# A change to a kernel

A Trainium2 kernel in Tile. Each change is traced through the code before it is run; then its result is given, and at the end why.

## The inputs

From the reference program:

~~~python
D_MODEL = 1024
BATCH = 1
SEQ = 256
DEPTH = 2
CTX_LEN = 256
GRID_W = 64
ROPE_DIM = 32
ROPE_BASE = 10000.0
DA_HEADS = 6
DA_QK = ROPE_DIM
DA_V = 2 * DA_QK
NA_HEADS = 6
NA_DIM = 64
NA_KH = 8
NA_KW = 16
MLA_HEADS = 4
MLA_Q_RANK = 256
MLA_KV_RANK = 128
MLA_NOPE = 64
MLA_ROPE = ROPE_DIM
MLA_V = 64
MIX_WIDTH = DA_HEADS * DA_V + NA_HEADS * NA_DIM + MLA_HEADS * MLA_V
SPLITS = (DA_HEADS * 2 * DA_QK, DA_HEADS * 2 * DA_QK, DA_HEADS * DA_V,
          NA_HEADS * NA_DIM, NA_HEADS * NA_DIM, NA_HEADS * NA_DIM,
          MLA_Q_RANK, MLA_KV_RANK, MLA_ROPE)
W_IN_COLS = sum(SPLITS)
SPLIT_POINTS = tuple(int(v) for v in np.cumsum(SPLITS)[:-1])
DA_SCALE = DA_QK ** -0.5
NA_SCALE = NA_DIM ** -0.5
MLA_SCALE = (MLA_NOPE + MLA_ROPE) ** -0.5
D_FF = 2816
CONV_W = 3
Q_BLOCK = 128
LN_EPS = 1e-6
NEG_INF = -1e30
DEEPNORM_ALPHA = (2 * DEPTH) ** 0.25
DEEPNORM_BETA = (8 * DEPTH) ** -0.25
kernel_name = "hybrid_diffmla_natten_convffn_dit"
~~~

The reference program's inputs, by name, type and shape:

~~~text
x: float32 [1, 256, 1024]
c: float32 [1, 1024]
ctx: float32 [1, 256, 1024]
c_ctx: float32 [1024]
w_ada: float32 [2, 1024, 6144]
b_ada: float32 [2, 6144]
w_in: float32 [2, 1024, 2720]
lam_q1: float32 [2, 32]
lam_k1: float32 [2, 32]
lam_q2: float32 [2, 32]
lam_k2: float32 [2, 32]
diff_norm_w: float32 [2, 64]
na_rpb: float32 [2, 6, 15, 31]
mla_q_norm_w: float32 [2, 256]
mla_kv_norm_w: float32 [2, 128]
w_uq: float32 [2, 256, 384]
w_ukv: float32 [2, 128, 512]
w_out: float32 [2, 1024, 1024]
ln1_g: float32 [2, 1024]
ln1_b: float32 [2, 1024]
w_up: float32 [2, 1024, 5632]
conv_w: float32 [2, 3, 5632]
conv_b: float32 [2, 5632]
w_down: float32 [2, 2816, 1024]
ln2_g: float32 [2, 1024]
ln2_b: float32 [2, 1024]
~~~

## The kernel

This version passes the check below. Parts that the changes do not touch are left out, as marked.

~~~python
import math
from contextlib import ExitStack
import numpy as np
import concourse.bass as bass
import concourse.tile as tile
from concourse import mybir
F32 = mybir.dt.float32
F32R = mybir.dt.float32r
AF = mybir.ActivationFunctionType
ALU = mybir.AluOpType
AX = mybir.AxisListType
PSUM = bass.MemoryType.PSUM
L = 2
D = 1024
KD = 8
SEQ = 256
GRID_W = 64
D_FF = 2816
NFF = 22
HA, HB, HC = 6, 6, 4
EPS = 1e-6
ALPHA = (2 * L) ** 0.25
A_SCALE = 32 ** -0.5
B_SCALE = 64 ** -0.5
C_SCALE = 96 ** -0.5
NEG = -1e30
CTX, LAT = slice(0, 256), slice(256, 512)
ROT = [16 * (i // 16) + (i % 16 + 8) % 16 for i in range(32)]
CORE = (("qf",), ("vm",), ("sq",), ("pT",), ("rpb",), ("p1",), ("rot",),
        ("cosk", "sink", "bones", "ones", "m01", "mneg"), ("st", "stq", "stk"), ("p0",), ("vt",))
ORDERS = ("v0 ck cq v1 mk aq0 mq ak1 bq2 C1 ak0 aq1 C0 aq2 A0 bk1 ak2 A1 bk2 bq1 A2 bk0 bq0 v2 B2 B0 W3 B1 W0 W1",
          "cq v0 ck v1 mq aq1 mk aq2 ak0 ak1 C0 aq0 C1 ak2 f A1 bq0 bk1 A0 bk0 bk2 bq1 A2 bq2 v2 B0 B1 W3 W1 B2 W0")
EARLY = (0, 4)
PF = 3
DP = (2, 1)
RX = 4
RING = 8
XB = (2, 2, 2, 3)
HMB = (2, 2, 3, 2)
PRE = ((0, 1),)
EF = (12, 13, 14)
NMOD = (1, 0, 5, 1, 5)
DEFER = ((2, 4), (1, 3))
class Slices:
    def __init__(self, ap, ring):
        self.ap, self.ring = ap, ring
    def raw(self, n):
        self.ring.append(self.ring.pop(0))
        return self.ring[-1]
    def tile(self, shape, dt, tag=None, name=None, bufs=1):
        o = {"ac0": 0, "ac1": 1024, "bada": 2048}[tag]
        return self.ap[:, o:o + shape[1]]
class Pools:
    def __init__(self, groups):
        self.groups = groups
    def tile(self, shape, dt, tag=None, name=None, bufs=1):
        key = tag or name
        for pl, keys in self.groups:
            if key in keys:
                return pl.tile(shape, dt, tag=key, name=name, bufs=bufs)
        raise KeyError(key)
def build(nc, tc, st, I, out):
    P = 128
    def pool(stack, name, side="left"):
        return stack.enter_context(tc.tile_pool(name=name, bufs=1, side=side, reuse_waits="tile"))
    const = pool(st, "const")
    sm = st.enter_context(tc.tile_pool(name="sm", bufs=8))
# ... lines 68 to 70 left out
    ps = st.enter_context(tc.tile_pool(name="ps", bufs=1, space=PSUM))
    dp = st.enter_context(tc.tile_pool(name="dp", bufs=1, space=bass.MemoryType.DRAM))
    V, S, G, T = nc.vector, nc.scalar, nc.gpsimd, nc.tensor
    def bank(tag, bufs):
        return ps.tile([P, 512], F32, tag=tag, name=tag, bufs=bufs)
    def acc():
        return bank("acc", 3)
    def adap():
        return bank("ada", 1)
    def scp():
        return bank("sc", 2)
    def tpp():
        return bank("tp", 2)
    def load(dst, src):
        nc.sync.dma_start(out=dst, in_=src)
    def wraw(n):
        return wp.tile([P, n], F32, tag="raw", name="raw", bufs=4)
    def wsplit(src, n, pl=None, tag="", bufs=3, ring=False):
        raw = pl.tile([P, n], F32, tag="raw" + tag, name="raw", bufs=1) if pl and bufs == 1 and not ring else wraw(n)
        load(raw, src)
        pl = pl or wp
        hi = pl.tile([P, n], F32R, tag="whi" + tag, name="whi", bufs=bufs)
        lo = pl.tile([P, n], F32R, tag="wlo" + tag, name="wlo", bufs=bufs)
        S.copy(hi, raw)
        V.tensor_tensor(lo, raw, hi.bitcast(F32), ALU.subtract)
        return hi, lo
    def split_from(src, hi, lo):
        S.copy(hi, src)
        V.tensor_tensor(lo, src, hi.bitcast(F32), ALU.subtract)
    def split_scaled(src, hi, lo, scale):
        S.mul(hi, src, scale)
        V.scalar_tensor_tensor(lo, src, scale, hi.bitcast(F32), ALU.mult, ALU.subtract)
    def mm3(o, lh, ll, rh, rl, first, last):
        T.matmul(o, lhsT=lh, rhs=rh, start=first, stop=False)
        T.matmul(o, lhsT=lh, rhs=rl, start=False, stop=False)
        return T.matmul(o, lhsT=ll, rhs=rh, start=False, stop=last).ins
    def f_mm(po, w, k0, ks, c, first, last):
        for k in ks:
            r = mm3(po[:, c], w[0][:, k - k0, :], w[1][:, k - k0, :], hT["hi"][:, k, c], hT["lo"][:, k, c],
                    first and k == ks[0], last and k == ks[-1])
        return r
    def v_mm(po, w, ks, pr, e, first, last):
        tok = slice(256 * pr + 128 * e, 256 * pr + 128 * e + 128)
        for k in ks:
            hi, lo = w[k // 4]
            r = mm3(po[:, 256 * e:256 * e + 256], hT["hi"][:, k, tok], hT["lo"][:, k, tok],
                    hi[:, k % 4, :], lo[:, k % 4, :], first and k == ks[0], last and k == ks[-1])
        return r
    def vk_cols(l, k0, n):
        return I["w_vk"][l, :, 288 * k0:288 * (k0 + n)]
    def kview(w, k):
        return [a.rearrange("p (k c) -> p k c", k=k) for a in w]
    LO, HI = list(range(4)), list(range(4, KD))
    early = {}
    cT = const.tile([P, KD, 2], F32, name="cT")
    load(cT, I["cT"])
    ident = const.tile([P, P], F32, name="ident")
    load(ident, I["ident"])
    scT = const.tile([P, KD, 32], F32, name="scT")
# ... lines 130 to 133 left out
    mhalf = const.tile([P, 1], F32, name="mhalf")
    V.memset(mhalf, -0.5)
    epsc = const.tile([P, 1], F32, name="epsc")
    V.memset(epsc, EPS)
    K = {}
    def load_consts():
        K["nrm"] = const.tile([P, L, 4], F32, name="nrm")
        load(K["nrm"], I["nrm"])
        K["lamv"] = const.tile([P, L, 4, 32], F32, name="lamv")
        load(K["lamv"].rearrange("p l a b -> p (l a b)"), I["lamv"].partition_broadcast(P))
    def load_tables(ap):
        for n, w in (("cosk", 256), ("sink", 256),
                     ("bones", 128), ("ones", 128), ("m01", 64), ("mneg", 64)):
            K[n] = ap.tile([P, w], F32, name=n)
            load(K[n], I[n])
    ROUNDS = {"e0": (0, 128), "e1": (256, 128), "e2": (512, 128), "e3": (768, 128), "a0": (0, 256), "a1": (512, 256), "b": (2048, 512), "c": (4096, 256), "d": (5120, 256)}
    adaT = {}
    garow = {}
    def ada_w(l, r, k, h, raw=wraw):
        c0 = ROUNDS[r][0]
        raw = raw(1024) if l or r == "d" else next_slot()
        src = I["w_ada"][l, k * P:(k + 1) * P]
        if r[0] == "a":
            src = src[:, 0:2048].rearrange("p (v s c) -> p s v c", v=2, s=2)[:, c0 // 512]
            load(raw.rearrange("p (v c) -> p v c", v=2), src)
        else:
            load(raw, src[:, c0 + 1024 * h:c0 + 1024 * h + 1024])
        return raw
    def ada_vec(l, r, ap, conds):
        w = ROUNDS[r][1]
        nh = w // 256
        po = None
        for h in range(nh):
            ac = [ap.tile([P, 1024], F32, tag=f"ac{c}", name="ac", bufs=1) for c in conds]
            for k in range(KD):
# ... lines 169 to 175 left out
                yield
            po = po or tpp()
            for c in conds:
                for j in range(4 // nh):
# ... lines 180 to 185 left out
        po = adap()
# ... lines 187 to 196 left out
    def ada_fin(l, r, po, pl, tags=("bada", "adarow", 512), bt=None):
        w = ROUNDS[r][1]
        if bt is None:
            bt = pl.tile([P, 512], F32, tag=tags[0], name="bada", bufs=1)[:, 0:w]
            load(bt, I["b_ada_" + r][l])
        row = pl.tile([P, tags[2]], F32, tag=tags[1], name="adarow", bufs=1)[:, 0:w]
        V.tensor_tensor(row, po[:, 0:w], bt, ALU.add)
        ni = w // 128
        if r != "d":
            pt = tpp()
            for i in range(ni):
                T.transpose(pt[:, 128 * i:128 * i + 128], row[:, 128 * i:128 * i + 128], ident)
            at = const.tile([P, 2, 4, ni], F32, tag="adaT" + r, name="adaT" + r, bufs=2)
            V.tensor_copy(at, pt[:, 0:w].rearrange("p (i j w) -> p w j i", i=ni, j=4)[:, 0:2])
            if r[0] in "ae":
                V.tensor_scalar_add(at[:, :, 2:4, :], at[:, :, 2:4, :], 1.0)
# ... lines 213 to 215 left out
        if r in "bd":
            scr = dp.tile([2, D], F32, tag="scr" + r, name="scr", bufs=2)
# ... lines 218 to 221 left out
    def pump(n):
        while n and pend:
            try:
                next(pend[0])
                n -= 1
            except StopIteration:
                pend.pop(0)
    def flush():
        while pend:
            pump(1)
    def shift_scale(l, ffn, k, c):
        def col(r, j, i):
            return adaT[l, r][:, c, j, i:i + 1]
        if not ffn and l == 0:
            return col(f"e{k // 2}", k % 2, 0), col(f"e{k // 2}", 2 + k % 2, 0)
        if not ffn:
            r = f"a{k // 4}"
            return col(r, k % 4 // 2, k % 2), col(r, 2 + k % 4 // 2, k % 2)
        return col("b", 2 + k // 4, k % 4), col("c", k // 2, k % 2)
    def gate_row(l, r, cond, j, slot):
        t = tmp.tile([P, 512], F32, tag=("bada", "adarow")[slot], name="gate", bufs=1)
        load(t, garow[l, r][cond, 512 * j:512 * j + 512].partition_broadcast(P))
        return t
    def lnrow(pl, name, l):
        t = pl.tile([P, D], F32, tag=name, name=name, bufs=1)
        load(t, I[name][l].partition_broadcast(P))
        return t
    hT = {"last": silu_c}
    def half_stats(src, j, sb=None):
        sb = sb or sm.tile([P, 2, 6], F32, tag="bn", name="bn")
        V.bn_stats(sb[:, j, :], src[:, 512 * j:512 * j + 512])
        return sb
    def stats(src, sb=None):
        sb = half_stats(src, 1, sb or half_stats(src, 0))
        mv = sm.tile([P, 4], F32, tag="mv", name="mv")
        V.bn_aggr(mv[:, 0:2], sb)
        V.tensor_scalar_add(mv[:, 2:3], mv[:, 1:2], EPS)
        rs = sm.tile([P, 2], F32, tag="rs", name="rs")
        hT["pow"] = G.tensor_tensor(rs[:, 0:1], mv[:, 2:3], mhalf, ALU.pow).ins
        return mv, rs
    def centred(src, sums, pl, jt):
        junk = pl.tile([P, 512], F32, tag=jt, name="junk", bufs=1 + (jt == "xn")).bitcast(mybir.dt.bfloat16)
        mv = sm.tile([P, 4], F32, tag="mv", name="mv")
        hT["nm"] = V.tensor_scalar(mv[:, 0:1], sums[0], sums[1], -1.0 / D, ALU.add, ALU.mult).ins
        hT["ac"] = S.activation(junk, src, AF.Square, bias=mv[:, 0:1], accum_out=mv[:, 1:2]).ins
        V.tensor_scalar(mv[:, 2:3], mv[:, 1:2], 1.0 / D, EPS, ALU.mult, ALU.add)
        rs = sm.tile([P, 2], F32, tag="rs", name="rs")
        hT["pow"] = G.tensor_tensor(rs[:, 0:1], mv[:, 2:3], mhalf, ALU.pow).ins
        return mv, rs
    def shift(mv, rs):
        V.scalar_tensor_tensor(rs[:, 1:2], mv[:, 0:1], -1.0, rs[:, 0:1], ALU.mult, ALU.mult)
    def new_h():
        hT["hi"] = h1.tile([P, KD, 512], F32R, tag="hi", name="hhi")
        hT["lo"] = h1.tile([P, KD, 512], F32R, tag="lo", name="hlo")
    def modulated(lp, l, ffn, t, src, normed=False, gs=((0, 4), (4, 4)), sums=None):
        cond = 1 if t < 2 else 0
        if not normed:
            mv, rs = sums
            V.tensor_tensor(rs[:, 1:2], mv[:, 0:1], rs[:, 0:1], ALU.mult)
        for k0, n in gs:
            xs = src[:, 128 * k0:128 * (k0 + n)]
            if normed:
                xn = xs
            else:
                xn = lp.tile([P, 512], F32, tag="xn", name="xn", bufs=XB[l + 2 * ffn])
                G.tensor_scalar(xn, xs, rs[:, 0:1], rs[:, 1:2], ALU.mult, ALU.add)
            pt = tpp()
            for i in range(n):
                T.transpose(pt[:, 128 * i:128 * i + 128], xn[:, 128 * i:128 * i + 128], ident)
            h = lp.tile([P, 4, 128], F32, tag="hmod", name="hmod", bufs=2 if normed else HMB[l + 2 * ffn])[:, 0:n, :]
            nm = NMOD[0 if normed else 1 + l + 2 * ffn]
            if nm > 4:
                nm = 4 if (k0 == 4) == (nm == 5) else 0
            for i in range(n):
                sh, scl = shift_scale(l, ffn, k0 + i, cond)
                if i >= nm:
                    S.activation(h[:, i, :], pt[:, 128 * i:128 * i + 128], AF.Identity, scale=scl, bias=sh)
                else:
                    V.tensor_scalar(h[:, i, :], pt[:, 128 * i:128 * i + 128], scl, sh, ALU.mult, ALU.add)
            hi = hT["hi"][:, k0:k0 + n, 128 * t:128 * t + 128]
            lo = hT["lo"][:, k0:k0 + n, 128 * t:128 * t + 128]
            hT["mod"] = S.copy(hi, h).ins
            V.tensor_tensor(lo, h, hi.bitcast(F32), ALU.subtract)
    def proj(w, cols, m=P):
        hi, lo = (a.rearrange("p (k c) -> p k c", k=KD) for a in w)
        po = acc()
        for c in cols:
            for k in range(KD):
                mm3(po[:m, c], hi[:, k, :], lo[:, k, :], hT["hi"][:, k, c], hT["lo"][:, k, c],
                    k == 0, k == KD - 1)
        return po
    def rope(ap, dst, po, p0, p1, cos, sin):
        r = ap.tile([P, 256], F32, tag="rot", name="rot", bufs=2)
        V.stream_shuffle(r[p0:p1], po[p0:p1, LAT], ROT)
        V.tensor_tensor(r[p0:p1], r[p0:p1], sin[p0:p1], ALU.mult)
        V.tensor_tensor(dst, po[p0:p1, LAT], cos[p0:p1], ALU.mult)
        V.tensor_tensor(dst, dst, r[p0:p1], ALU.add)
    def softmax_rows(sc, nk, ap, tag):
        nm = sm.tile([P, 1], F32, tag="nm", name="nm")
        V.reduce_max(nm, sc[:, 0:nk], axis=AX.X, negate=True)
        p = ap.tile([P, 512], F32, tag=tag, name="p", bufs=2)
        sums = sm.tile([P, 2], F32, tag="sums", name="sums")
        hT["exp"] = S.activation(p[:, 0:nk], sc[:, 0:nk], AF.Exp, bias=nm, accum_out=sums[:, 0:1]).ins
        V.reciprocal(sums[:, 1:2], sums[:, 0:1])
        return p, sums
    def to_pT(ap, p, nk):
        pT = ap.tile([P, 4, 128], F32, tag="pT", name="pT", bufs=4)
        pt = tpp()
        for kc in range(nk // P):
            T.transpose(pt[:, 128 * kc:128 * kc + 128], p[:, 128 * kc:128 * kc + 128], ident)
        S.copy(pT[:, 0:nk // P, :], pt[:, 0:nk].rearrange("p (k q) -> p k q", q=P))
        return pT
    def pv(po, qt, pTs, vt, c0, nk):
        n = nk // P
        for kc in range(n):
            for e in range(2):
                T.matmul(po[64 * e:64 * e + 64, 128 * qt:128 * qt + 128],
                         lhsT=vt[:, kc, c0 + 64 * e:c0 + 64 * e + 64],
                         rhs=pTs[e][:, kc, :], start=(kc == 0), stop=(kc == n - 1), tile_position=(0, 64 * e))
    ALL = slice(0, 512)
    K["res"] = None
    xr = {}
    lst = ExitStack()
    lp = pool(lst, "la0", "right")
    xin = {}
    xn0 = {}
    def load_x(ts):
        for t in ts:
            x = lp.tile([P, D], F32, tag="xin", name="xin", bufs=4)
            src = I["ctx"] if t < 2 else I["x"]
            load(x, src[(t % 2) * P:(t % 2) * P + P, :])
            xin[t] = x
    def norm_x(ts):
        for t in ts:
            mv, rs = stats(xin[t])
            shift(mv, rs)
            S.activation(xin[t], xin[t], AF.Identity, scale=rs[:, 0:1], bias=rs[:, 1:2])
    def next_slot():
        return ring.tile([P, 1024], F32, tag="rawr", name="rawr", bufs=RING)
    def load_round(s):
        raws = [lp.tile([P, 1024], F32, tag="rawx", name="rawx", bufs=RX) if s == 2 else next_slot() for _ in range(4)]
        for kp, raw in enumerate(raws):
            load(raw, I["w_ada_e"][s, kp])
        return raws
    def load_early(s):
        raw = lp.tile([P, 1280], F32, tag="rawe", name="rawe", bufs=2)
        load(raw, I["w_e"][s])
        return raw
    def split_early(raw):
        hi = lp.tile([P, 1280], F32R, tag="ehi", name="ehi", bufs=2)
        lo = lp.tile([P, 1280], F32R, tag="elo", name="elo", bufs=2)
        split_from(raw, hi, lo)
        return kview((hi, lo), 2)
    def ada_round(s, raws):
        po = adap()
        for k in range(KD):
            for g in range(4):
                T.matmul(po[32 * g:32 * g + 32, 0:128], lhsT=scT[:, k, :],
                         rhs=raws[k // 2][:, 512 * (k % 2) + 128 * g:512 * (k % 2) + 128 * g + 128],
                         start=(k == 0), stop=(k == KD - 1), tile_position=(0, 32 * g))
        ada_fin(0, f"e{s}", po, tmp, bt=ebias[:, 128 * s:128 * s + 128])
    def h_chunk(k, groups):
        pt = tpp()
        h = lp.tile([P, 512], F32, tag="hmod", name="hmod", bufs=3)
        for pr in groups:
            for t in (2 * pr, 2 * pr + 1):
                T.transpose(pt[:, 128 * t:128 * t + 128], xin[t][:, 128 * k:128 * k + 128], ident)
        for pr in groups:
            c = slice(256 * pr, 256 * pr + 256)
            sh, scl = shift_scale(0, False, k, 1 - pr)
            S.activation(hT["hi"][:, k, c], pt[:, c], AF.Identity, scale=scl, bias=sh)
            V.tensor_scalar(h[:, c], pt[:, c], scl, sh, ALU.mult, ALU.add)
        c = slice(256 * min(groups), 256 * max(groups) + 256)
        V.tensor_tensor(hT["lo"][:, k, c], h[:, c], hT["hi"][:, k, c].bitcast(F32), ALU.subtract)
    def early_f(n, w, k, cols):
        c0 = 128 * n
        mm3(ef[n][:, cols], w[0][:, k % 2, c0:c0 + 128], w[1][:, k % 2, c0:c0 + 128],
            hT["hi"][:, k, cols], hT["lo"][:, k, cols], k == 0 and cols != CTX, k == KD - 1)
    def early_v(w, k, pr):
        for e in range(2):
            tok = slice(256 * pr + 128 * e, 256 * pr + 128 * e + 128)
            mm3(evb[pr][:, 256 * e:256 * e + 256], hT["hi"][:, k, tok], hT["lo"][:, k, tok],
                w[0][:, k % 2, 384:640], w[1][:, k % 2, 384:640], k == 0 and e == 0, k == KD - 1 and e == 1)
    new_h()
    ring_st = ExitStack()
    ring = pool(ring_st, "ring")
    load_x([2, 3])
    ebias = lp.tile([P, 512], F32, name="ebias")
# ... lines 410 to 419 left out
    for s in range(4):
# ... lines 421 to 429 left out
        if s < 3:
            wes.append(load_early(s + 1))
            raws, nxt = nxt, load_round(s + 2) if s < 2 else None
        if s == 3:
# ... lines 434 to 447 left out
        for k in ks:
            for n in range(len(EF)):
                early_f(n, w, k, ALL)
            if s < 3 and k == ks[0]:
                ada_round(s + 1, raws)
            for pr in (1, 0):
# ... lines 454 to 458 left out
    for l in range(L):
# ... lines 460 to 464 left out
        nq = 256 if last else 512
        q0c = 256 if last else 0
        toks = [2, 3] if last else [2, 3, 0, 1]
        conds = [0] if last else [0, 1]
# ... lines 469 to 473 left out
        pr = sm.tile([P, 2, 32], F32, tag="lampr", name="lampr", bufs=2)
        lam = sm.tile([P, 4], F32, tag="lam", name="lam")
# ... lines 476 to 482 left out
        nw = sm.tile([P, 4], F32, tag="nw", name="nw")
        V.tensor_scalar_mul(nw[:, 0:1], K["nrm"][:, l, 0:1], 1.0 - lam_init)
        V.tensor_scalar_mul(nw[:, 1:3], K["nrm"][:, l, 1:3], C_SCALE)
        core = ExitStack()
        ap = Pools([(pool(core, f"at{l}_{i}", "right"), keys) for i, keys in enumerate(CORE)])
        load_tables(ap)
        vt = ap.tile([P, 4, 800], F32, name="vt")
        vm = ap.tile([P, 4, 256], F32, name="vm")
        def proj_v(u):
            if u == 1:
                return proj_vk()
            c0 = 272 * u
            pos, w, ks, prs = early.pop("v", (None, {}, LO + HI, (1, 0)))
            for kb in sorted({k // 4 for k in ks}):
                w[kb] = w.get(kb) or kview(wsplit(I["w_v"][l, u, kb], 1024), 4)
            for pr in (1, 0):
                if not pos:
                    pump(PF)
                po = pos[pr] if pos else acc()
                for e in range(2):
                    if pr in prs:
                        v_mm(po, w, ks, pr, e, ks[0] == 0, e == 1 or ks[0] == 0)
                S.copy(vt[:, 2 * pr:2 * pr + 2, c0:c0 + 256], po.rearrange("p (t c) -> p t c", t=2))
        def vk_weights():
            vkw.update(early.pop("vk", None) or {k0: kview(wsplit(vk_cols(l, k0, 3), 864), 3) for k0 in (0, 3)})
            raw = wraw(576)
            load(raw, vk_cols(l, 6, 2))
            hi, lo = (st_k().rearrange("p a c -> p (a c)")[:, 0:576] for _ in range(2))
            split_from(raw, hi, lo)
            vkw[6] = kview((hi, lo), 2)
        vkw = {}
        def proj_vk():
            w = vkw
            for t in (2, 3, 0, 1):
                tok = slice(128 * t, 128 * t + 128)
                po = acc() if last and t % 2 else scp()
                for k in range(KD):
                    hi, lo = w[k // 3 * 3]
                    mm3(po[:, 0:288], hT["hi"][:, k, tok], hT["lo"][:, k, tok], hi[:, k % 3, :], lo[:, k % 3, :],
                        k == 0, k == KD - 1)
                pump(PF)
                S.copy(vt[:, t, 256:544], po[:, 0:288])
        def fm(i, cols):
            if i in early:
                po, w, rest = early.pop(i)
                k0 = 0 if w else 4
                w = w or kview(wsplit(I["w_f"][l, i, :, 512:1024], 512), 4)
                for c, ks in rest:
                    f_mm(po, w, k0, ks, c, False, c == CTX)
                return po
            w = wsplit(I["w_f"][l, i], 1024)
            pump(PF)
            return proj(w, [LAT, CTX] if cc["early"] and cols == ALL else [cols])
        def score3(banks, q, k, rows, r0, qs, nk):
            for t, (a, b) in enumerate(((0, 0), (0, 1), (1, 0))):
                for n, sc in enumerate(banks):
                    r = slice(r0 + rows * n, r0 + rows * n + rows)
                    T.matmul(sc[:, 0:nk], lhsT=q[r, a, qs], rhs=k[r, b, 0:nk], start=t == 0, stop=t == 2,
                             tile_position=(r.start, 0))
        def st_q(dt=F32R):
            return ap.tile([P, 2, nq], dt, tag="stq" if last else "st", name="stq", bufs=7 if last else 9)
        def st_k(dt=F32R):
            return ap.tile([P, 2, 512], dt, tag="stk" if last else "st", name="stk", bufs=8 if last else 9)
        late = ([], [])
        def drain(n, lag):
            while len(late[n]) > lag:
                late[n].pop(0)()
        def heads(i, sco, vv, c0, fin):
            for name, q0, nk in streams:
                box = {}
                for qt in range(2):
                    qs = slice(q0 - q0c + 128 * qt, q0 - q0c + 128 * qt + 128)
                    pTs = []
                    def finish(qt=qt, pTs=pTs, box=box, nk=nk, q0=q0):
                        if qt == 0:
                            box["po"] = tpp()
                        pv(box["po"], qt, pTs, vv, c0 + 128 * i, nk)
                        if qt == 1:
                            fin(box["po"][:, 0:256], slice(q0 - q0c, q0 - q0c + 256))
                    for e in range(2):
                        p = sco(2 * i + e, e, qs, qt, nk, name)
                        def transposed(p=p, e=e, pTs=pTs, nk=nk, finish=finish):
                            pTs.append(to_pT(ap, p, nk))
                            if e == 1:
                                late[1].append(finish)
                        late[0].append(transposed)
                        drain(0, 1)
                        drain(1, 1)
        def simple_fin(k):
            def f(po, c):
                split_from(po, mix[0][:, k, c], mix[1][:, k, c])
            return f
        def normed(sc, nk):
            p, s = softmax_rows(sc, nk, ap, "p0")
            V.tensor_scalar_mul(p[:, 0:nk], p[:, 0:nk], s[:, 1:2])
            return p
        aqs, aks = {}, {}
        def proj_aq(i):
            po = fm(i, qc)
            q = ap.tile([P, 512], F32, tag="qf", name="qf", bufs=2)
            rope(ap, q[:, LAT], po, 0, P, K["cosk"], K["sink"])
            if not last:
                S.copy(q[:, CTX], po[:, CTX])
            aqs[i] = st_q()
            split_scaled(q[:, qc], aqs[i][:, 0, :], aqs[i][:, 1, :], A_SCALE)
        def proj_ak(i):
            po = fm(3 + i, ALL)
            k = ap.tile([P, 512], F32, tag="qf", name="kf", bufs=2)
            rope(ap, k[:, LAT], po, 0, P, K["cosk"], K["sink"])
            S.copy(k[:, CTX], po[:, CTX])
            aks[i] = st_k()
            split_from(k, aks[i][:, 0, :], aks[i][:, 1, :])
        def attn_a(i):
            def sco(h, e, qs, qt, nk, name):
                banks = [scp() for _ in range(2)]
                score3(banks, aqs[i], aks[i], 32, 64 * e, qs, nk)
                (p0, s0), (p1, s1) = [softmax_rows(sc, nk, ap, f"p{m}") for m, sc in enumerate(banks)]
                V.tensor_tensor(s1[:, 1:2], s1[:, 1:2], lam[:, 2:3], ALU.mult)
                V.tensor_scalar_mul(p1[:, 0:nk], p1[:, 0:nk], s1[:, 1:2])
                V.scalar_tensor_tensor(p0[:, 0:nk], p0[:, 0:nk], s0[:, 1:2], p1[:, 0:nk], ALU.mult, ALU.add)
                return p0
            def fin(po, c):
                sq = ap.tile([P, 256], F32, tag="sq", name="sq", bufs=2)
                S.activation(sq, po, AF.Square)
                pm = tpp()
                T.matmul(pm[:, 0:256], lhsT=K["bones"], rhs=sq, start=True, stop=True)
                S.activation(sq, pm[:, 0:256], AF.Ln, bias=epsc)
                S.activation(sq, sq, AF.Exp, scale=-0.5)
                V.scalar_tensor_tensor(sq, po, nw[:, 0:1], sq, ALU.mult, ALU.mult)
                split_from(sq, mix[0][:, i, c], mix[1][:, i, c])
            heads(i, sco, vt, 0, fin)
        bqs, bks = {}, {}
        def proj_bq(i):
            po = fm(6 + i, qc)
            bqs[i] = st_q()
            split_scaled(po[:, qc], bqs[i][:, 0, :], bqs[i][:, 1, :], B_SCALE)
        def proj_bk(i):
            po = fm(9 + i, ALL)
            bks[i] = st_k()
            split_from(po, bks[i][:, 0, :], bks[i][:, 1, :])
        def attn_b(i):
            banks = []
            def sco(h, e, qs, qt, nk, name):
                if e == 0:
                    banks[:] = [scp() for _ in range(2)]
                    score3(banks, bqs[i], bks[i], 64, 0, qs, nk)
                sc = banks[e]
                if name == "lat":
                    bt = ap.tile([P, 256], F32, tag="rpb", name="rpb", bufs=3)
                    load(bt, I["rpb"][l, h, qt])
                    b3 = bt.rearrange("p (a c) -> p a c", c=64)
                    with tc.issue_after(hT["pow"]):
                        G.tensor_tensor(b3, b3, K["m01"].unsqueeze(1).to_broadcast([P, 4, 64]), ALU.mult)
                    G.tensor_tensor(b3, b3, K["mneg"].unsqueeze(1).to_broadcast([P, 4, 64]), ALU.add)
                    V.tensor_tensor(sc[:, LAT], sc[:, LAT], bt, ALU.add)
                return normed(sc, nk)
            heads(i, sco, vt, 416 if i else 384, simple_fin(3 + i))
        def rms_fm(pos, n, c, wcol, dst):
            pm = tpp()
            sqs = []
            for po in pos:
                sq = ap.tile([P, 512], F32, tag="p0", name="csq", bufs=2)
                S.activation(sq[:, c], po[:, c], AF.Square)
                sqs.append(sq)
            for i, sq in enumerate(sqs):
                T.matmul(pm[:, c], lhsT=K["ones"], rhs=sq[:, c], start=(i == 0), stop=(i == len(sqs) - 1))
# ... lines 649 to 651 left out
            tq = ap.tile([P, 512], F32, tag="p1", name="tq", bufs=2)
# ... lines 653 to 656 left out
            for i, po in enumerate(pos):
                y = ap.tile([P, 512], F32, tag="p1", name="cy", bufs=2)
                V.scalar_tensor_tensor(y[:, c], po[:, c], wcol[:, i:i + 1], sq[:, c], ALU.mult, ALU.mult)
                split_from(y[:, c], dst[0][i], dst[1][i])
        mq, mk = [], []
        cc = {}
        def proj_cq():
            cq = [st_q() for _ in range(2)]
            cc["q"] = cq
            rms_fm([fm(12, qc), fm(13, qc)], 256, qc, nw[:, 1:3],
                   [[cq[j][:, i, :] for i in range(2)] for j in range(2)])
        def proj_ck():
            cc["kv"] = st_k()
            rms_fm([fm(14, ALL)], 128, ALL, K["nrm"][:, l, 3:4], [[cc["kv"][:, j, :]] for j in range(2)])
        def proj_mk():
            ckv = cc["kv"]
            pkr = tpp()
            for t in range(4):
                T.transpose(pkr[0:96, 128 * t:128 * t + 128], vt[:, t, 448:544], ident)
            mk.extend([st_k(F32) for _ in range(2)])
            kr = mk[0][64:96, 0, :]
            rope(ap, kr[:, LAT], pkr, 64, 96, K["cosk"], K["sink"])
            S.copy(kr[:, CTX], pkr[64:96, CTX])
            for h in range(1, 4):
                G.tensor_copy(mk[h // 2][64:96, h % 2, :], kr)
            uh, ul = wsplit(I["w_ukv"][l], 512)
            for i in range(2):
                po = acc()
                c = slice(128 * i, 128 * i + 128)
                mm3(po, uh[:, c], ul[:, c], ckv[:, 0, :], ckv[:, 1, :], True, True)
                S.copy(mk[i][0:64, 0, :], po[0:64, :])
                S.copy(mk[i][0:64, 1, :], po[64:128, :])
            for t in range(4):
                po = acc()
                tok = slice(128 * t, 128 * t + 128)
                mm3(po[:, 0:256], ckv[:, 0, tok], ckv[:, 1, tok], uh[:, 256:512], ul[:, 256:512], True, True)
                S.copy(vm[:, t, :], po[:, 0:256])
        def proj_mq():
            cq = cc["q"]
            qh, ql = (a.rearrange("p (k c) -> p k c", k=2) for a in wsplit(I["w_uq"][l], 768))
            mq.extend([st_q(F32) for _ in range(2)])
            for i in range(3):
                po = acc()
                for k in range(2):
                    c = slice(128 * i, 128 * i + 128)
                    mm3(po[:, qc], qh[:, k, c], ql[:, k, c], cq[0][:, k, :], cq[1][:, k, :], k == 0, k == 1)
                if i < 2:
                    for e in range(2):
                        S.copy(mq[i][0:64, e, :], po[64 * e:64 * e + 64, qc])
            q = ap.tile([P, 512], F32, tag="qf", name="qr", bufs=2)
            rope(ap, q[:, LAT], po, 0, P, K["cosk"], K["sink"])
            if not last:
                S.copy(q[:, CTX], po[:, CTX])
            for h in range(4):
                S.copy(mq[h // 2][64:96, h % 2, :], q[32 * h:32 * h + 32, qc])
        def attn_c(i):
            def sco(h, e, qs, qt, nk, name):
                sc = scp()
                T.matmul(sc[:, 0:nk], lhsT=mq[i][0:96, e, qs], rhs=mk[i][0:96, e, 0:nk], start=True, stop=True)
                return normed(sc, nk)
            heads(i, sco, vm, 0, simple_fin(6 + i))
        if not last:
            pend.extend([ada(l, "b"), ada(l, "c")])
        outp = {}
        odone = []
        def out_mm(po, t, jb, w, kk, done):
            j = 2 * jb + kk
            tok = slice(128 * t - q0c, 128 * t - q0c + 128)
            c = slice(512 * kk, 512 * kk + 512)
            mm3(po, mix[0][:, j, tok], mix[1][:, j, tok], w[0][:, c], w[1][:, c],
                not done and kk == 0, len(done) == 3 and kk == 1)
        def out_early(jb):
            for hf in range(2 if last else 1):
                w = wsplit(I["w_out"][l, hf, jb], 1024)
                for t in toks:
                    if not odone:
                        outp[t, hf] = acc() if len(outp) < 3 else adap()
                for kk in range(2):
                    for t in toks:
                        out_mm(outp[t, hf], t, jb, w, kk, odone)
            odone.append(jb)
        parts = {"W": out_early, "cq": proj_cq, "ck": proj_ck, "mk": proj_mk, "mq": proj_mq, "v": proj_v, "aq": proj_aq,
                 "ak": proj_ak, "bq": proj_bq, "bk": proj_bk, "A": attn_a, "B": attn_b, "C": attn_c, "f": flush}
        seq = ORDERS[l].split()
        for n, part in enumerate(seq):
            if part[0] in "ABC" and not mix:
                flush()
                ring_st.close()
                h2 = pool(hst, f"h2{l}")
                mix.extend(h2.tile([P, KD, nq], F32R, tag=v, name="mix" + v) for v in ("hi", "lo"))
            cc["early"] = n < EARLY[l]
            if not n:
                vk_weights()
            parts[part.rstrip("0123")](*map(int, part[len(part.rstrip("0123")):]))
        with tc.issue_after(hT["exp"]):
            S.preload_act_table_set("silu_and_others")
        drain(0, 0)
        drain(1, 0)
        core.close()
        def resid(ts, name):
            rp = pool(rst if ts[0] < 2 else st, name, "right")
            for t in ts:
                xr[t] = rp.tile([P, D], F32, name=f"xr{t}")
                src = I["ctx"] if t < 2 else I["x"]
                load(xr[t], src[(t % 2) * P:(t % 2) * P + P, :])
        rst = ExitStack()
        if l == 0:
            resid([2, 3], "rlat")
            resid([0, 1], "rctx")
        rsum = {}
        def gated(gates, po, t, hf):
            c = slice(512 * hf, 512 * hf + 512)
            if hf == 0:
                rsum[t] = sm.tile([P, 4], F32, tag="rsum", name="rsum")
                V.memset(rsum[t][:, 3:4], 0.0)
            V.tensor_tensor(po, po, gates[1 if t < 2 else 0], ALU.mult)
            V.scalar_tensor_tensor(xr[t][:, c], xr[t][:, c], ALPHA, po, ALU.mult, ALU.add,
                                   accum_out=rsum[t][:, hf:hf + 1])
        pst = {}
        first_half = {}
        def out_norm(pl, g, b, t):
            mv, rs = stats(xr[t], first_half[t])
            y = pl.tile([P, D], F32, tag="pn", name="pn", bufs=2)
            halves = [slice(512 * hf, 512 * hf + 512) for hf in range(2)]
            for c in halves:
                V.scalar_tensor_tensor(y[:, c], xr[t][:, c], mv[:, 0:1], g[:, c], ALU.subtract, ALU.mult)
            for c in halves:
                V.scalar_tensor_tensor(xr[t][:, c], y[:, c], rs[:, 0:1], b[:, c], ALU.mult, ALU.add)
                load(out[128 * (t - 2):128 * (t - 2) + 128, c], xr[t][:, c])
        def jt(pl):
            return "junk" if pl is lf else "xn"
        def pre(pl, g, t):
            r = rsum[t]
            mv, rs = centred(xr[t], (r[:, 0:1], r[:, 1:2]), pl, jt(pl))
            pst[t] = mv, rs, pl, g
        def pre2(t):
            mv, rs, pl, g = pst[t]
            y = pl.tile([P, D], F32, tag="pn", name="pn", bufs=1 + last)
            V.scalar_tensor_tensor(y, xr[t], mv[:, 0:1], g, ALU.add, ALU.mult)
            pst[t] = y, rs
        def post(pl, b, t):
            r = rsum[t]
            y, rs = pst.pop(t)
            hT["dv"] = V.scalar_tensor_tensor(xr[t], y, rs[:, 0:1], b, ALU.mult, ALU.add, accum_out=r[:, 2:3]).ins
            pst[t] = centred(xr[t], (r[:, 2:3], r[:, 3:4]), pl, jt(pl))
        def token_major(pl, rnd, name, order, act, off, wpl, nres, head, tail, allres=False, nkeep=0):
            nb = len(order)
            def mm(po, t, jb, w, kk, first=None, fin=None):
                j = 2 * jb + kk
                first = jb == order[0] if first is None else first
                fin = jb == order[-1] if fin is None else fin
                tok = slice(128 * t - off, 128 * t - off + 128)
                c = slice(512 * kk, 512 * kk + 512)
                mm3(po, act(0, j)[:, tok], act(1, j)[:, tok], w[0][:, c], w[1][:, c],
                    first and kk == 0, fin and kk == 1)
            def blk(ws, hf, jb, n):
                if jb not in ws:
                    ws[jb] = wsplit(I[name][l, hf, jb], 1024, wpl, f"s{hf}", n)
                return ws[jb]
# ... lines 816 to 841 left out
            st_ord = [order[:nb - nres] for _ in passes]
            if nkeep and len(passes) > 1:
                st_ord[1] = st_ord[0][-nkeep:] + st_ord[0][:-nkeep]
            blocks = [(0, jb) for jb in rem] + [(1, jb) for jb in st_ord[0]]
# ... lines 846 to 848 left out
            def fetch(n):
                while blocks and len(ready) < n:
                    hf, jb = blocks.pop(0)
                    ready.append(wsplit(I[name][l, hf, jb], 1024))
            def take():
                fetch(1)
                w = ready.pop(0)
                return w
# ... lines 857 to 871 left out
            for n, ts in enumerate(passes):
                pos = {t: acc() for t in ts}
                for i, jb in enumerate(st_ord[n]):
                    w = kept.pop(jb, None) or take()
                    if n == 0 and len(passes) > 1 and jb in st_ord[1][:nkeep]:
                        kept[jb] = w
                    elif not kept:
                        fetch(1)
                    pump(DP[1])
                    for kk in range(2):
                        for t in ts:
                            mm(pos[t], t, jb, w, kk, i == 0, nres == 0 and i == nb - 1)
                for t in ts:
                    for jb in order[nb - nres:]:
                        w = blk(ws, 1, jb, nres)
                        for kk in range(2):
                            mm(pos[t], t, jb, w, kk, nres == nb and jb == order[0], jb == order[-1])
                    gated(gates, pos[t], t, 1)
                    head(t)
# ... lines 891 to 895 left out
        JB = 14
        nlat = 0 if last else 3
        off = 256 if last else 0
        conv = up.tile([P, 2 * NFF, 4], F32, name="conv")
        load(conv, I["conv"][l])
        gt = []
        def g_tiles(pl, n, name, shared=False):
            ts = [pl.tile([P, n, nq], F32R, tag=h if shared else name + h, name=name + h) for h in ("hi", "lo")]
            gt.extend([(ts[0][:, i, :], ts[1][:, i, :]) for i in range(n)])
        def gsl(v, j):
            return gt[j][v]
        def up_pair(j, c):
            n = c.stop - c.start
            co = slice(c.start - off, c.stop - off)
            u = []
            for v in range(2):
# ... lines 912 to 918 left out
                t = up.tile([P, nq], F32, tag=f"u{v}", name="u", bufs=2)[:, 0:n]
# ... lines 920 to 923 left out
                V.scalar_tensor_tensor(t3[:, :, 0:255], p3[:, :, 1:], cw[:, 2:3], t3[:, :, 0:255], ALU.mult, ALU.add)
                u.append(t)
                if v == 0 or j % 4 == 0:
                    pump(1)
# ... lines 928 to 940 left out
        def head1(t):
            pre(lf, g1, t)
            if not (last and t == 3):
                pre2(t)
        def tail1(ts):
# ... lines 946 to 951 left out
            for t in ts:
                if last and t == 3:
                    with tc.issue_after(hT["nm"]):
                        pre2(t)
                with tc.issue_after(nm):
                    post(lf, b1, t)
                if last and t == 2:
                    modulated(lf, l, True, t, xr[t], sums=pst.pop(t))
                if t == 3:
# ... lines 961 to 963 left out
            for t in ts:
                if t in pst:
                    modulated(lf, l, True, t, xr[t], sums=pst.pop(t))
            if last and PRE:
                hT["t3"] = hT["mod"],
            if mix_up:
                up_pair(2, LAT)
        token_major(pp, "b", "w_out", [3, 0, 1, 2], lambda v, j: mix[v][:, j, :], 256 if last else 0, wo, 4, head1, tail1,
                    allres=last)
        npre = 2 if last and PRE else 0
        if not npre:
            wo_st.close()
# ... lines 976 to 985 left out
        if not last:
            av = pool(ust, "av", "right")
            pend.append(ada_vec(l, "d", av, (0, 1)))
            pend.extend([ada_vec(l + 1, "a0", av, (0, 1)), ada_vec(l + 1, "a1", av, (0, 1))])
        for j in range(nlat + npre, NFF):
# ... lines 991 to 995 left out
        if not last:
            free = [h1.tile([P, KD, 512], F32R, tag=n, name="ada" + n).bitcast(F32).rearrange("p k c -> p (k c)")
# ... lines 998 to 1000 left out
        def head2(t):
            if last:
                out_norm(pq, g2, b2, t)
            else:
                pre(pq, g2, t)
                pre2(t)
# ... lines 1007 to 1033 left out
def _tables():
# ... lines 1035 to 1051 left out
    col = np.arange(GRID_W)
    c0 = np.clip(col - 8, 0, GRID_W - 16)
    band = (col[None, :] >= c0[:, None]) & (col[None, :] < c0[:, None] + 16)
    band = np.broadcast_to(band[None, :, :], (2, GRID_W, GRID_W)).reshape(128, GRID_W)
    c["m01"] = band.astype(f)
    c["mneg"] = np.where(band, 0.0, NEG).astype(f)
    return c
def _layout(I):
    f = np.float32
    A = _tables()
# ... lines 1062 to 1064 left out
    A["w_ada"] = I["w_ada"]
    for r, c0, n in (("b", 2048, 512), ("c", 4096, 256), ("d", 5120, 256)):
        b = np.zeros((L, 4, 32, n), f)
        b[:, :, 0:2, :] = I["b_ada"][:, c0:c0 + 4 * n].reshape(L, 4, 1, n)
        A["b_ada_" + r] = b.reshape(L, 128, n)
    A["w_ada_e"] = I["w_ada"][0, :, 0:2048].reshape(4, 2, 128, 2, 4, 256).transpose(4, 0, 2, 1, 3, 5).reshape(4, 4, 128, 1024)
    for s in range(4):
        b = np.zeros((L, 4, 32, 128), f)
        b[:, :, 0:2, :] = I["b_ada"][:, 0:2048].reshape(L, 2, 4, 2, 1, 128)[:, :, s].reshape(L, 4, 1, 128)
        A.setdefault("b_ada_e", []).append(b[0].reshape(128, 128))
    A["b_ada_e"] = np.concatenate(A["b_ada_e"], 1)
    for s in range(2):
# ... lines 1077 to 1109 left out
def kernel(**inputs):
    import concourse.bacc as bacc
    from concourse.bass_utils import run_bass_kernel_spmd
    arrays = _layout({k: np.asarray(v) for k, v in inputs.items()})
    nc = bacc.Bacc("TRN2", target_bir_lowering=False, num_devices=1)
    I = {n: nc.dram_tensor(f"in_{n}", a.shape, F32, kind="ExternalInput").ap() for n, a in arrays.items()}
    o = nc.dram_tensor("out_0", (SEQ, D), F32, kind="ExternalOutput").ap()
    with tile.TileContext(nc) as tc:
        with ExitStack() as st:
            build(nc, tc, st, I, o)
    r = run_bass_kernel_spmd(nc, [{f"in_{n}": a for n, a in arrays.items()}], core_ids=[0])
    return r.results[0]["out_0"].reshape(1, SEQ, D)
~~~

## The check

Each version is built for the chip and then run in the instruction-level simulator with its race detector on. The run must end, and the outputs must be finite and agree with the reference within bounds. A version can fail by a data race, a semaphore race, a deadlock, NaN or inf, wrong values, a read of memory that it has not written, or a refusal by the build. The simulator fills memory that was never written with NaN and refuses most reads of bytes that still belong to an earlier tile. Tile gives a tile its slot at its first write; tiles of one tag take their slots in the order in which the code first writes them, while other ready work may be reordered; a deadlock over slots is found when the kernel is built.

## Change 1, to the kernel above

~~~diff
--- before.py
+++ after.py
@@ -324,18 +324,16 @@
         hT["exp"] = S.activation(p[:, 0:nk], sc[:, 0:nk], AF.Exp, bias=nm, accum_out=sums[:, 0:1]).ins
         V.reciprocal(sums[:, 1:2], sums[:, 0:1])
         return p, sums
-    def to_pT(ap, p, nk):
-        pT = ap.tile([P, 4, 128], F32, tag="pT", name="pT", bufs=4)
+    def to_pT(p, nk, pT, qt):
         pt = tpp()
         for kc in range(nk // P):
             T.transpose(pt[:, 128 * kc:128 * kc + 128], p[:, 128 * kc:128 * kc + 128], ident)
-        S.copy(pT[:, 0:nk // P, :], pt[:, 0:nk].rearrange("p (k q) -> p k q", q=P))
-        return pT
-    def pv(po, qt, pTs, vt, c0, nk):
+        S.copy(pT[:, 0:nk // P, 128 * qt:128 * qt + 128], pt[:, 0:nk].rearrange("p (k q) -> p k q", q=P))
+    def pv(po, pTs, vt, c0, nk):
         n = nk // P
         for kc in range(n):
             for e in range(2):
-                T.matmul(po[64 * e:64 * e + 64, 128 * qt:128 * qt + 128],
+                T.matmul(po[64 * e:64 * e + 64, 0:256],
                          lhsT=vt[:, kc, c0 + 64 * e:c0 + 64 * e + 64],
                          rhs=pTs[e][:, kc, :], start=(kc == 0), stop=(kc == n - 1), tile_position=(0, 64 * e))
     ALL = slice(0, 512)
@@ -549,21 +547,18 @@
                 late[n].pop(0)()
         def heads(i, sco, vv, c0, fin):
             for name, q0, nk in streams:
-                box = {}
+                pTs = [ap.tile([P, 4, 256], F32, tag="pT", name="pT", bufs=4) for _ in range(2)]
+                def finish(pTs=pTs, nk=nk, q0=q0):
+                    po = tpp()
+                    pv(po, pTs, vv, c0 + 128 * i, nk)
+                    fin(po[:, 0:256], slice(q0 - q0c, q0 - q0c + 256))
                 for qt in range(2):
                     qs = slice(q0 - q0c + 128 * qt, q0 - q0c + 128 * qt + 128)
-                    pTs = []
-                    def finish(qt=qt, pTs=pTs, box=box, nk=nk, q0=q0):
-                        if qt == 0:
-                            box["po"] = tpp()
-                        pv(box["po"], qt, pTs, vv, c0 + 128 * i, nk)
-                        if qt == 1:
-                            fin(box["po"][:, 0:256], slice(q0 - q0c, q0 - q0c + 256))
                     for e in range(2):
                         p = sco(2 * i + e, e, qs, qt, nk, name)
-                        def transposed(p=p, e=e, pTs=pTs, nk=nk, finish=finish):
-                            pTs.append(to_pT(ap, p, nk))
-                            if e == 1:
+                        def transposed(p=p, e=e, qt=qt, pTs=pTs, nk=nk, finish=finish):
+                            to_pT(p, nk, pTs[e], qt)
+                            if e == 1 and qt == 1:
                                 late[1].append(finish)
                         late[0].append(transposed)
                         drain(0, 1)
@@ -726,6 +721,7 @@
             mm3(po, mix[0][:, j, tok], mix[1][:, j, tok], w[0][:, c], w[1][:, c],
                 not done and kk == 0, len(done) == 3 and kk == 1)
         def out_early(jb):
+            drain(1, 0)
             for hf in range(2 if last else 1):
                 w = wsplit(I["w_out"][l, hf, jb], 1024)
                 for t in toks:
~~~

### Trace

1. The hunks in order.
 - `to_pT` takes a ready tile and writes columns `128*qt` to `128*qt+128` of it; tags "pT" and "tp".
 - `pv` writes `po[64*e:64*e+64, 0:256]` in one matmul per (kc, e), with `rhs=pTs[e][:, kc, :]` now 256 wide.
 - `heads` makes two `[P, 4, 256]` "pT" tiles per stream, `bufs=4`, and queues one `finish` per stream.
 - `out_early` begins with `drain(1, 0)`.

2. Shapes. A latent stream has nk = 512 if its keys cover both token groups. The `streams` line is not printed, but `nk` reaches the transposes, the copy and `pv` alike. With nk = 512, a copy moves `pt[:, 0:512]` seen as [128, 4, 128] into `pT[:, 0:4, 128*qt:...]`, also [128, 4, 128]. With nk = 256, both sides are [128, 2, 128]. `pv` reads kc below nk//128 only, so chunks 2 and 3 of a short stream are never read. Columns 0:128 come from the qt = 0 copy and 128:256 from the qt = 1 copy. Are both emitted before the read? `finish` is queued only under `if e == 1 and qt == 1`, after that call's own `to_pT`; the three other `transposed` calls of the stream precede it in the list. Every byte read has its writer.

3. The matmul operands: lhsT is [128, 64], rhs is [128, 256] fp32, and the output is 64 partitions by 1 KiB in one 2 KiB bank. The Trainium skill's PSUM page bounds a matmul output at 512 fp32 columns, so the width is legal. `start` is true at kc = 0 for each e, with the two accumulations interleaved in one bank. That page says a clearing matmul acts on the bank times the quadrants written: e = 0 writes quadrants 0 and 1, e = 1 writes 2 and 3. Neither clears the other's bits. The old form reopened the bank at qt = 1; now each half is opened once. Different column tiles may use one bank at once on disjoint partitions.

4. Slots of "pT". Can four slots starve? Take consecutive streams n, n+1, n+2.
 - Stream n writes slots 0 and 1. Its fourth `transposed` stays in `late[0]`, because `drain(0, 1)` leaves one.
 - The first `sco` of n+1 is followed by that fourth copy; finish(n) enters `late[1]` and finish(n-1) runs.
 - Stream n+1 then takes slots 2 and 3. After the first `sco` of n+2, its fourth copy runs, finish(n+1) is queued, and `drain(1, 1)` issues finish(n).
 - Only at the second `sco` of n+2 does the first copy of n+2 ask for slot 0.

 The release of slot 0 depends on finish(n), whose instructions are written earlier. That closes the cycle question; creating the tiles early costs nothing, since the slot comes at first write, and pTs[0] is written before pTs[1].

5. The "tp" banks, two of them. `finish` takes `po` and `fin` of attn_a takes `pm` at once; `po` is last read by the scalar_tensor_tensor after `pm` has been read. Two banks serve two live tiles. Before the change a `po` stayed open across several `to_pT` calls; now nothing comes between. Pressure falls.

6. Order of `mix` writes against `out_early`, which reads chunks 2jb and 2jb+1. Does the longer lag let a W read precede a write?
 - Layer 1 ends `B0 B1 W3 W1 B2 W0`. Taking the single latent stream there (nq = 256 and q0c = 256 fit it), at the end of B1 `late[0]` holds B1's last transpose and `late[1]` holds finish(B0). W1 reads mix[2] and mix[3]. mix[3] comes from finish(B0), and without the new line it would be unwritten. `drain(1, 0)` in W3 issues it. finish(A2), giving mix[2], ran at B1's first step.
 - W3 reads mix 6 and 7, from C0 and C1, long finished. W0 reads mix 0 and 1, from A0 and A1, finished before B1.
 - Layer 0 ends `B2 B0 W3 B1 W0 W1`. W3 drains B0's first stream. B1's first step queues B0's second finish, and B1's second stream runs it. W1 finds mix[2] and mix[3] complete.
 - Chunks 4 and 5 are not read early; `drain(0, 0)` then `drain(1, 0)` before `core.close()` flush the rest, the first feeding the second.

7. Lifetimes of what a delayed `finish` reads. It reads `vv` (vt or vm), single tiles living until `core.close()`. Could a later `proj_v` overwrite vt columns that a waiting finish needs? `v2` writes 544:800, while a waiting A reads below 384. Disjoint. The closures bind pTs, nk and q0 as defaults; `fin`, `vv`, `c0` and `i` belong to one `heads` call.

8. Space. Each "pT" slot grows from 2048 to 4096 bytes, so 8192 more. Bytes in layer 1's core:
 - qf 4096, vm 4096, sq 2048, pT 16384, rpb 3072, p1 4096, rot 2048, tables 3584, stq 14336, stk 32768, p0 4096, vt 12800. Sum 103424.
 - Outside it: hT 32768, mix 16384, weights 16384 + 24576 = 40960, gate/adarow 4096, residual rows 8192, visible constants about 3616, visible small tags about 2816.
 - Total about 212256, against about 208 KiB after the descriptor scratch named on the SBUF page. Spare: a few hundred bytes.

9. Layer 0 in the same way: core 93184, mix 32768, no residual rows yet, total about 210208. The ring's 32768 is closed before `mix` opens. Layer 1 is the tighter place. Lines 68 to 70 and 130 to 133 and parts of each layer's head are left out, so the sum cannot be settled to the byte; on the printed tiles it fits.

10. Engine legality: `S.copy` from PSUM to strided SBUF fp32 writes is plain. `drain` inside `out_early` adds only instructions that would be issued later anyway, on the same tags, and needs no bank of "acc" or "ada".

11. Weighing. The riskiest new access is the W1 read of mix[3] in layer 1, closed by `drain(1, 0)` in the preceding W3. Slots, banks and accumulation bits close too. What remains is the build's space total, which fits narrowly on the visible lines; a refusal for lack of room is the only fault left with weight. The forecast is a pass.

Verdict before the run: it passes the check (chance of passing: 73 in 100).

### Result

The version passed the check. It also gave the right result on a Trainium2 chip.

## Why change 1 passed

A near version read memory that it had not written, or went out of bounds:

~~~text
RuntimeError: Attempt to read data for sbuf tensor mixhi_7546 (id: 1099) accessed memory that's potentially conflicting with
  - gChi_3981 (line 898, 
~~~

From that version to this one:

~~~diff
--- before.py
+++ after.py
@@ -722,4 +722,5 @@
                 not done and kk == 0, len(done) == 3 and kk == 1)
         def out_early(jb):
+            drain(1, 0)
             for hf in range(2 if last else 1):
                 w = wsplit(I["w_out"][l, hf, jb], 1024)
~~~

In the passing kernel, `finish` was queued once per `qt`, so B1's own first finish pushed out B0's last. The change queues one per stream under `if e == 1 and qt == 1`, and `drain(1, 1)` keeps one back.

With layer 1's single stream (its printed order ends `B0 B1 W3 W1 B2 W0`), `late[1]` still holds B0's finish when B1 ends. That finish writes `mix` chunk 3 through `simple_fin(3 + i)`. W1 reads chunks 2 and 3 by `j = 2 * jb + kk`.

`drain(1, 0)` at the head of `out_early` issues B0's finish already in W3, so chunk 3 has its writer in program order before the read.

The near version differs only by that line. Its message names a read of `mixhi_7546` touching memory of `gChi_3981`: an earlier tile's bytes, not yet rewritten in `mix`. The message names no instruction, so that W1's chunk 3 is the read is likely, not stated.

The rule, that a read needs its bytes written first, comes from the code's order and the message.

The trace in hindsight. The forecast was right. Step 6 decided it: it walks the queue to B0's finish, says chunk 3 would be unwritten without the new line, and names the line. The near run bears that out.

Recounted: 103424, 212256, 93184 and 210208 all come out; the four-slot walk in step 4 holds, and `v2` writes 544:800 against A's reads below 384.

Steps 8 and 9 rest on left-out lines, and step 6 takes the single stream in layer 1 from `nq` and `q0c`, as `streams` is not printed. The result settles the open doubt over space: the build accepted the larger "pT" tiles. No second fault was named.

To carry over. When deferred closures are queued less often but the queue's lag count stays the same, walk the queue to every early reader of their output and check that the writer has been issued before it.
